# Strassen-style weight preparation in `Up.turn` and `Local.turn`: subtractions moved from GpSimd to the Vector engine, with weight splits and raw loads reordered

A Trainium2 kernel in Tile, reviewed for correctness before it was run.

## The reference

~~~python
import math
import numpy as np
import jax
import jax.numpy as jnp
from jax import lax
D_MODEL = 1024
BATCH = 1
SEQ = 1024
DEPTH = 2
EPS = 1e-6
ROPE_THETA = 10000.0
MASK_VALUE = -1e30
DN_HEADS = 4
DN_DK = 128
DN_DV = 128
DN_CONV = 4
DN_CHUNK = 64
SC_CHANNELS = 512
SC_CONV = 3
HG_HEADS = 4
HG_DK = 128
HG_DV = 128
HG_CHUNK = 64
SWA_PATTERNS = ((128, 1), (512, 4), (2048, 16))
SWA_HEADS = 4
SWA_DH = 128
FFN_HIDDEN = -(-8 * D_MODEL // (3 * 256)) * 256
DN_W = DN_HEADS * DN_DK
DN_VW = DN_HEADS * DN_DV
AB_SPLITS = (2 * DN_W + DN_VW, DN_VW, DN_HEADS, DN_HEADS, SC_CHANNELS, SC_CHANNELS, SC_CHANNELS)
AB_IN = sum(AB_SPLITS)
AB_OUT = DN_VW + SC_CHANNELS
HG_W = HG_HEADS * HG_DK
HG_VW = HG_HEADS * HG_DV
SWA_W = len(SWA_PATTERNS) * SWA_HEADS * SWA_DH
CD_SPLITS = (HG_W, HG_W, HG_VW, HG_VW, SWA_W, SWA_W, SWA_W)
CD_IN = sum(CD_SPLITS)
CD_OUT = HG_VW + SWA_HEADS * SWA_DH
N_EVEN = (DEPTH + 1) // 2
N_ODD = DEPTH // 2
kernel_name = 'hybrid_deltanet_shortconv_hgrn2_dilated_swa'
def rms_norm(x, g):
    xf = x.astype(jnp.float32)
    y = xf * lax.rsqrt(jnp.mean(xf * xf, axis=-1, keepdims=True) + EPS)
    return (y * g.astype(jnp.float32)).astype(x.dtype)
def l2_normalize(x):
    xf = x.astype(jnp.float32)
    return xf * lax.rsqrt(jnp.sum(xf * xf, axis=-1, keepdims=True) + EPS)
def split_cols(a, sizes):
    return jnp.split(a, [int(s) for s in np.cumsum(sizes)[:-1]], axis=-1)
def causal_depthwise_conv(x, w):
    width = w.shape[0]
    t = x.shape[1]
    xp = jnp.pad(x, ((0, 0), (width - 1, 0), (0, 0)))
    return sum(xp[:, j:j + t] * w[j] for j in range(width))
def masked_exp(mask, logits):
    return jnp.where(mask, jnp.exp(jnp.where(mask, logits, 0.0)), 0.0)
def rope(x, pos):
    dh = x.shape[-1]
    half = dh // 2
    inv_freq = ROPE_THETA ** (-jnp.arange(half, dtype=jnp.float32) * 2.0 / dh)
    ang = pos.astype(jnp.float32)[:, None] * inv_freq[None, :]
    shape = (1, x.shape[1]) + (1,) * (x.ndim - 3) + (half,)
    cos = jnp.cos(ang).reshape(shape)
    sin = jnp.sin(ang).reshape(shape)
    xf = x.astype(jnp.float32)
    x1, x2 = xf[..., :half], xf[..., half:]
    return jnp.concatenate([x1 * cos - x2 * sin, x1 * sin + x2 * cos], axis=-1).astype(x.dtype)
def to_chunks(a, c):
    b, t = a.shape[:2]
    a = a.reshape((b, t // c, c) + a.shape[2:])
    return jnp.moveaxis(jnp.moveaxis(a, 1, 0), 2, 3)
def from_chunks(a):
    a = jnp.moveaxis(jnp.moveaxis(a, 3, 2), 0, 1)
    n_b, n, c, h, d = a.shape
    return a.reshape(n_b, n * c, h, d)
def gated_delta_rule(q, k, v, g, beta):
    f32 = jnp.float32
    b, t, h, dk = q.shape
    dv = v.shape[-1]
    c = DN_CHUNK
    q, k, v = (to_chunks(a.astype(f32), c) for a in (q, k, v))
    gc = jnp.cumsum(to_chunks(g.astype(f32), c), axis=-1)
    bt = to_chunks(beta.astype(f32), c)
    causal = jnp.tril(jnp.ones((c, c), bool))
    decay = masked_exp(causal, gc[..., :, None] - gc[..., None, :])
    kk = jnp.einsum('nbhcd,nbhsd->nbhcs', k, k)
    a_strict = jnp.where(jnp.eye(c, dtype=bool), 0.0, bt[..., None] * kk * decay)
    rhs = jnp.concatenate([v * bt[..., None], k * (bt * jnp.exp(gc))[..., None]], axis=-1)
    sol = lax.linalg.triangular_solve(a_strict + jnp.eye(c, dtype=f32), rhs,
                                      left_side=True, lower=True, unit_diagonal=True)
    u_base, w = sol[..., :dv], sol[..., dv:]
    qk = jnp.einsum('nbhcd,nbhsd->nbhcs', q, k) * decay
    q_dec = q * jnp.exp(gc)[..., None]
    k_dec = k * jnp.exp(gc[..., -1:] - gc)[..., None]
    g_tot = jnp.exp(gc[..., -1])
    def step(state, inp):
        u_b, w_c, qk_c, qd_c, kd_c, gt_c = inp
        u = u_b - jnp.einsum('bhcd,bhde->bhce', w_c, state)
        o = jnp.einsum('bhcd,bhde->bhce', qd_c, state) + jnp.einsum('bhcs,bhse->bhce', qk_c, u)
        state = state * gt_c[..., None, None] + jnp.einsum('bhcd,bhce->bhde', kd_c, u)
        return state, o
    s0 = jnp.zeros((b, h, dk, dv), f32)
    _, o = lax.scan(step, s0, (u_base, w, qk, q_dec, k_dec, g_tot))
    return from_chunks(o)
def hgrn2_recurrence(q, k, v, log_f):
    f32 = jnp.float32
    b, t, h, dk = q.shape
    dv = v.shape[-1]
    c = HG_CHUNK
    q, k, v, lf = (to_chunks(a.astype(f32), c) for a in (q, k, v, log_f))
    bcum = jnp.cumsum(lf, axis=3)
    causal = jnp.tril(jnp.ones((c, c), bool))[:, :, None]
    def step(state, inp):
        q_c, k_c, v_c, b_c = inp
        decay = masked_exp(causal, b_c[:, :, :, None, :] - b_c[:, :, None, :, :])
        attn = jnp.einsum('bhtsd,bhsd->bhts', decay * q_c[:, :, :, None, :], k_c)
        o = (jnp.einsum('bhts,bhse->bhte', attn, v_c)
             + jnp.einsum('bhtd,bhde->bhte', q_c * jnp.exp(b_c), state))
        b_last = b_c[:, :, -1:, :]
        state = (state * jnp.exp(b_last[:, :, 0, :, None])
                 + jnp.einsum('bhsd,bhse->bhde', k_c * jnp.exp(b_last - b_c), v_c))
        return state, o
    s0 = jnp.zeros((b, h, dk, dv), f32)
    _, o = lax.scan(step, s0, (q, k, v, bcum))
    return from_chunks(o)
def dilated_window_attention(q, k, v, window, dilation):
    f32 = jnp.float32
    b, t, h, dh = q.shape
    span = window // dilation
    length = t // dilation
    nb = -(-length // span)
    pad = nb * span - length
    def blocks(a):
        a = a.astype(f32).reshape(b, length, dilation, h, dh).transpose(0, 2, 3, 1, 4)
        a = jnp.pad(a, ((0, 0), (0, 0), (0, 0), (0, pad), (0, 0)))
        return a.reshape(b, dilation, h, nb, span, dh)
    def with_prev(a):
        prev = jnp.pad(a, ((0, 0), (0, 0), (0, 0), (1, 0), (0, 0), (0, 0)))[:, :, :, :-1]
        return jnp.concatenate([prev, a], axis=4)
    qb = blocks(q)
    kb = with_prev(blocks(k))
    vb = with_prev(blocks(v))
    s = jnp.einsum('brhnqd,brhnkd->brhnqk', qb, kb) * (dh ** -0.5)
    qi = jnp.arange(span)[:, None]
    kj = jnp.arange(2 * span)[None, :]
    dist = qi + span - kj
    in_range = jnp.arange(nb)[:, None, None] * span + kj - span >= 0
    valid = (dist >= 0) & (dist <= span) & in_range
    s = jnp.where(valid, s, MASK_VALUE)
    m = jnp.max(s, axis=-1, keepdims=True)
    p = jnp.where(valid, jnp.exp(s - m), 0.0)
    l = jnp.sum(p, axis=-1, keepdims=True)
    o = jnp.einsum('brhnqk,brhnkd->brhnqd', p / l, vb)
    lse = (m + jnp.log(l))[..., 0]
    o = o.reshape(b, dilation, h, nb * span, dh)[:, :, :, :length].transpose(0, 3, 1, 2, 4).reshape(b, t, h, dh)
    lse = lse.reshape(b, dilation, h, nb * span)[..., :length].transpose(0, 3, 1, 2).reshape(b, t, h)
    return o, lse
def mixer_ab(h, w_in, conv_w, a_log, dt_bias, norm_g, sc_conv_w, w_out):
    f32 = jnp.float32
    b, t, _ = h.shape
    qkv, z, beta_raw, alpha_raw, gate_b, gate_c, sc_in = split_cols(h @ w_in, AB_SPLITS)
    qkv = jax.nn.silu(causal_depthwise_conv(qkv, conv_w))
    q, k, v = split_cols(qkv, (DN_W, DN_W, DN_VW))
    q = l2_normalize(q.reshape(b, t, DN_HEADS, DN_DK)) * (DN_DK ** -0.5)
    k = l2_normalize(k.reshape(b, t, DN_HEADS, DN_DK))
    v = v.reshape(b, t, DN_HEADS, DN_DV)
    beta = jax.nn.sigmoid(beta_raw.astype(f32))
    g = -jnp.exp(a_log.astype(f32)) * jax.nn.softplus(alpha_raw.astype(f32) + dt_bias.astype(f32))
    o_a = gated_delta_rule(q, k, v, g, beta)
    o_a = (rms_norm(o_a, norm_g) * jax.nn.silu(z.reshape(b, t, DN_HEADS, DN_DV))).reshape(b, t, DN_VW)
    o_b = gate_b * causal_depthwise_conv(gate_c * sc_in, sc_conv_w)
    return jnp.concatenate([o_a.astype(h.dtype), o_b.astype(h.dtype)], axis=-1) @ w_out
def mixer_cd(h, w_in, lower_bound, norm_g, w_out):
    f32 = jnp.float32
    b, t, _ = h.shape
    hq, hf, hi, hg, sq, sk, sv = split_cols(h @ w_in, CD_SPLITS)
    lb = lower_bound.astype(f32)
    hf = hf.astype(f32)
    f_gate = lb + (1.0 - lb) * jax.nn.sigmoid(hf)
    log_f = jnp.log(f_gate)
    k_in = (1.0 - lb) * jax.nn.sigmoid(-hf)
    hgrn_heads = lambda a, d: a.reshape(b, t, HG_HEADS, d)
    o_c = hgrn2_recurrence(hgrn_heads(jax.nn.silu(hq), HG_DK), hgrn_heads(k_in, HG_DK),
                           hgrn_heads(hi, HG_DV), hgrn_heads(log_f, HG_DK))
    o_c = (rms_norm(o_c, norm_g) * jax.nn.sigmoid(hgrn_heads(hg, HG_DV).astype(f32))).reshape(b, t, HG_VW)
    n_pat = len(SWA_PATTERNS)
    pos = jnp.arange(t)
    sq = rope(sq.reshape(b, t, n_pat, SWA_HEADS, SWA_DH), pos)
    sk = rope(sk.reshape(b, t, n_pat, SWA_HEADS, SWA_DH), pos)
    sv = sv.reshape(b, t, n_pat, SWA_HEADS, SWA_DH)
    outs, lses = [], []
    for p, (window, dilation) in enumerate(SWA_PATTERNS):
        o_p, lse_p = dilated_window_attention(sq[:, :, p], sk[:, :, p], sv[:, :, p], window, dilation)
        outs.append(o_p)
        lses.append(lse_p)
    wts = jax.nn.softmax(jnp.stack(lses, axis=-1), axis=-1)
    o_d = jnp.einsum('bthpd,bthp->bthd', jnp.stack(outs, axis=3), wts).reshape(b, t, SWA_HEADS * SWA_DH)
    return jnp.concatenate([o_c.astype(h.dtype), o_d.astype(h.dtype)], axis=-1) @ w_out
def swiglu(h, w_gate, w_up, w_down):
    return (jax.nn.silu(h @ w_gate) * (h @ w_up)) @ w_down
def setup_inputs(seed: int = 0) -> dict:
    key = jax.random.key(seed)
    keys = iter(jax.random.split(key, 24))
    f32 = jnp.float32
    def dense(shape, fan_in):
        return jax.random.normal(next(keys), shape, f32) * (fan_in ** -0.5)
    def gain(shape):
        return 1.0 + 0.02 * jax.random.normal(next(keys), shape, f32)
    x = jax.random.normal(next(keys), (BATCH, SEQ, D_MODEL), f32)
    norm_mix_g = gain((DEPTH, D_MODEL))
    norm_ffn_g = gain((DEPTH, D_MODEL))
    norm_final_g = gain((D_MODEL,))
    ab_w_in = dense((N_EVEN, D_MODEL, AB_IN), D_MODEL)
    dn_conv_w = dense((N_EVEN, DN_CONV, 2 * DN_W + DN_VW), DN_CONV)
    dn_a_log = jnp.log(jax.random.uniform(next(keys), (N_EVEN, DN_HEADS), f32, 1.0, 16.0))
    dt = jnp.exp(jax.random.uniform(next(keys), (N_EVEN, DN_HEADS), f32, math.log(1e-3), math.log(1e-1)))
    dn_dt_bias = dt + jnp.log(-jnp.expm1(-dt))
    dn_norm_g = gain((N_EVEN, DN_DV))
    sc_conv_w = dense((N_EVEN, SC_CONV, SC_CHANNELS), SC_CONV)
    ab_w_out = dense((N_EVEN, AB_OUT, D_MODEL), AB_OUT)
    cd_w_in = dense((N_ODD, D_MODEL, CD_IN), D_MODEL)
    hg_lower_bounds = 0.1 * jax.random.normal(next(keys), (N_ODD, HG_W), f32)
    hg_norm_g = gain((N_ODD, HG_DV))
    cd_w_out = dense((N_ODD, CD_OUT, D_MODEL), CD_OUT)
    ffn_w_gate = dense((DEPTH, D_MODEL, FFN_HIDDEN), D_MODEL)
    ffn_w_up = dense((DEPTH, D_MODEL, FFN_HIDDEN), D_MODEL)
    ffn_w_down = dense((DEPTH, FFN_HIDDEN, D_MODEL), FFN_HIDDEN)
    return {'x': x, 'norm_mix_g': norm_mix_g, 'norm_ffn_g': norm_ffn_g, 'norm_final_g': norm_final_g,
            'ab_w_in': ab_w_in, 'dn_conv_w': dn_conv_w, 'dn_a_log': dn_a_log, 'dn_dt_bias': dn_dt_bias,
            'dn_norm_g': dn_norm_g, 'sc_conv_w': sc_conv_w, 'ab_w_out': ab_w_out,
            'cd_w_in': cd_w_in, 'hg_lower_bounds': hg_lower_bounds, 'hg_norm_g': hg_norm_g,
            'cd_w_out': cd_w_out, 'ffn_w_gate': ffn_w_gate, 'ffn_w_up': ffn_w_up, 'ffn_w_down': ffn_w_down}
def reference(x, norm_mix_g, norm_ffn_g, norm_final_g, ab_w_in, dn_conv_w, dn_a_log, dn_dt_bias,
              dn_norm_g, sc_conv_w, ab_w_out, cd_w_in, hg_lower_bounds, hg_norm_g, cd_w_out,
              ffn_w_gate, ffn_w_up, ffn_w_down):
    sm = jax.nn.softmax(hg_lower_bounds.astype(jnp.float32), axis=0)
    lower_bounds = jnp.cumsum(sm, axis=0) - sm[0]
    h = x
    for layer in range(DEPTH):
        i = layer // 2
        hn = rms_norm(h, norm_mix_g[layer])
        if layer % 2 == 0:
            h = h + mixer_ab(hn, ab_w_in[i], dn_conv_w[i], dn_a_log[i], dn_dt_bias[i], dn_norm_g[i],
                             sc_conv_w[i], ab_w_out[i])
        else:
            h = h + mixer_cd(hn, cd_w_in[i], lower_bounds[i], hg_norm_g[i], cd_w_out[i])
        hn = rms_norm(h, norm_ffn_g[layer])
        h = h + swiglu(hn, ffn_w_gate[layer], ffn_w_up[layer], ffn_w_down[layer])
    return rms_norm(h, norm_final_g)
_drawn_inputs = setup_inputs
def setup_inputs(seed=0):
    import zlib
    import numpy as np
    out = dict(_drawn_inputs(seed))
    spreads = {}
    factors = {'norm_ffn_g': 3.262, 'norm_final_g': 2.998, 'dn_norm_g': 7.178, 'hg_norm_g': 8.0}
    for name, (base, spread) in spreads.items():
        noise = np.random.default_rng([zlib.crc32(name.encode()), seed]).standard_normal(out[name].shape)
        drawn = base * np.exp(spread * noise) if base else spread * noise
        out[name] = jnp.asarray(drawn.astype(out[name].dtype))
    for name, factor in factors.items():
        out[name] = (out[name] * factor).astype(out[name].dtype)
    return out
~~~

## The kernel before

This version passed the check below.

Parts that the change does not touch are left out, as marked.

~~~python
from contextlib import ExitStack
import numpy as np
import concourse.bass as bass
import concourse.tile as tile
from concourse import mybir
from concourse._compat import with_exitstack
F32 = mybir.dt.float32
F32R = mybir.dt.float32r
I32 = mybir.dt.int32
AF = mybir.ActivationFunctionType
ALU = mybir.AluOpType
PSUM = bass.MemoryType.PSUM
DRAM = bass.MemoryType.DRAM
MULT, ADD, SUB, MAX, MIN = ALU.mult, ALU.add, ALU.subtract, ALU.max, ALU.min
P = 128
T_LEN = 1024
DM = 1024
KT = DM // P
NH = 2
HT = 512
ALL = slice(0, HT)
EPS = 1e-6
NEG = -1e30
NF = 22
KH = KT // 2
ND = 4 * (NF // 2) * P
SB = 256
PAIRS = [(None, h) for h in range(4)] + [(p, h) for p in (1, 2, 0) for h in range(4)]
VGROUPS = ((8, 2), (10, 2), (40, 4), (44, 4), (48, 4))
R_MIX, R_FFN, R_FIN, R_CONV, R_SC, R_DNG, R_HGG, R_LB, R_ADT, R_END = 0, 16, 32, 40, 88, 100, 101, 102, 106, 114
C_ID, C_DIA, C_SEL, C_SWA, C_SW2, C_TRI, C_DM, C_RM, C_END = 0, 128, 160, 168, 424, 552, 680, 808, 1320
LV_SMALL = (1, 2, 4, 8, 16)
CX = 3 * P + P + 96
# ... lines 34 to 39 left out
W_AT = weight_chunks()
@with_exitstack
def hybrid_trunk_kernel(ctx: ExitStack, tc: tile.TileContext, x_t, w_all, w_down, w_ba, vecs, c_f, c_i, c_rope, out):
    nc = tc.nc
    V, S, G, T = nc.vector, nc.scalar, nc.gpsimd, nc.tensor
    dma = nc.sync.dma_start
    def pool(name, side="left", space=None):
# ... lines 47 to 51 left out
        return tc.tile_pool(name=name, bufs=1, **kw)
# ... lines 53 to 57 left out
    cf = const.tile([P, C_TRI], F32, name="cf")
    ci = const.tile([P, 5, 32], I32, name="ci")
    vec = const.tile([P, R_END], F32, name="vec")
# ... lines 61 to 65 left out
    onesn = const.tile([P, 32], F32, name="onesn")
    V.memset(onesn, 1.0 / DM)
    mhalf = const.tile([P, 16], F32, name="mhalf")
    const.tile([P, 48], F32, name="pad")
    V.memset(mhalf, -0.5)
    def psg():
        return ps.tile([P, HT], F32, tag="g", name="psg", bufs=2)
    def psu():
        return ps.tile([P, HT], F32, tag="u", name="psu", bufs=3)
    def psm():
        return ps.tile([P, HT], F32, tag="m", name="psm", bufs=3)
# ... lines 77 to 79 left out
    def unit():
        return ring.tile([P, 2, DM], F32R, tag="w", name="w", bufs=4)
    def wload(*names, ahead=0, halves=False):
        us = []
        for n in names:
            us.append(unit())
            raw = ring.tile([P, DM], F32, tag="raw", name="raw", bufs=2)
# ... lines 87 to 112 left out
    def quarter(pool_=None, name="hn"):
        p, n = (hnp, 8) if pool_ is None else (pool_, 6)
        return tuple(p.tile([P, KH, HT], F32R, tag="hn", name=name + "hl"[z], bufs=n) for z in range(2))
    hd = [[dr.tile([P, KT, HT], F32, name=f"hd{j}{i}") for i in range(NH)] for j in range(3)]
    cat = [[dr.tile([KT, P, HT], F32, name=f"cat{i}{j}") for j in range(NH)] for i in range(2)]
    class Trunk:
# ... lines 119 to 124 left out
        def tmp(self, tag, shape=(HT,), bufs=1, dt=F32):
            return self.p.tile([P] + list(shape), dt, tag=tag, name=tag, bufs=bufs)
        def begin(self, half, src, ds=range(KT)):
            self.h[half] = [self.hp.tile([P, KH, HT], F32, tag=f"h{half}{i}", name=f"h{half}{i}", bufs=1)
# ... lines 129 to 217 left out
    class Up:
        def __init__(self, layer, left):
            self.layer, self.left, self.n = layer, left, 0
            self.hid = dr.tile([NH, NF, P, HT], F32, name=f"hid{layer}")
            self.ts = dr.tile([4, NF // 2, P, HT], F32, name=f"ts{layer}")
            self.sums_d = dr.tile([4, P, ND], F32, name=f"sd{layer}")
            self.tiles, self.mid, self.blocks, self.block = {}, {}, 0, None
            self.units = {f: {} for f in range(NF)}
            self.x, self.y, self.z, self.u2, self.g1, self.c22 = {}, {}, {}, {}, {}, {}
            self.snaps = self.right = None
            self.late, self.lead, self.lead_w = [], [], []
        def source(self, kind, f):
            return w_all[W_AT[kind, self.layer, f]]
        def raw(self, kind, f, spare=False):
            t = self.left.tile([P, DM], F32, tag="spare", name="raw", bufs=1) if spare else \
                ring.tile([P, DM], F32, tag="raw", name="raw", bufs=2)
            dma(t, self.source(kind, f))
            return t
        def take(self):
            self.n += 1
            i = self.n - 9
            return self.right.tile([P, 2, DM], F32R, tag=f"w{i % 6}", name="w", bufs=1) if i >= 0 and i % 6 < 2 else unit()
        def part(self, f, src, left, right, later=None, u=None):
            u = u or self.take()
            c = slice(0 if left else HT, DM)
# ... lines 243 to 253 left out
        def sums(self, a, b):
            s = self.left.tile([P, DM], F32, tag="s", name="ws", bufs=1)
# ... lines 256 to 261 left out
        def part_a(self, f, a):
            self.part(f, a, "a11", "a12")
        def part_b(self, f, s):
            self.part(f, s, "s2", "s1")
        def part_c(self, f, b):
            self.part(f, b, "s3", "a22")
        def part_d(self, f, a):
            self.part(f, a, None, "s4")
        def prod(self, o, f, name, b, first=True, last=True, ks=range(KH), late=False):
            w = self.units[f][name]
# ... lines 272 to 289 left out
        def scratch(self, name):
            return self.snaps.tile([P, HT], F32, tag="kl", name=name, bufs=6)
# ... lines 292 to 294 left out
        def kept(self, left, name):
            if left:
                return self.scratch(name)
            return self.right.tile([P, HT], F32, tag="kr", name=name, bufs=2)
        def p6(self, f, t2):
            self.prod(self.x[f], f, "s2", t2, first=False)
            s = self.u2[f] = self.kept(f < 3, "u2")
            S.copy(s, self.x[f])
        def p7(self, f, t3):
            self.prod(self.x[f], f, "s3", t3, first=False)
        def add22(self, f):
            c = self.c22[f] = self.kept(f >= 3, "c22")
            S.copy(c, self.x[f])
            V.tensor_tensor(c, c, self.z[f], op=ADD)
        def hidden(self):
            return self.right.tile([P, HT], F32, tag="hid", name="hid", bufs=4)
        def end21(self, f, t4):
            x = self.x.pop(f)
            self.prod(x, f, "a22", t4, first=False)
            h = self.first.pop() if self.first else self.hidden()
            V.tensor_tensor(h, self.g1.pop(f), x, op=MULT)
            dma(self.hid[0, f], h)
            self.tiles[f] = [h]
        def end12(self, f, b22):
            z = self.z.pop(f)
            self.prod(z, f, "s4", b22, first=False)
            del self.units[f]
            h = self.hidden()
            V.tensor_tensor(h, self.u2.pop(f), z, op=ADD)
            S.activation(h, h, AF.Silu)
            G.tensor_tensor(h, h, self.c22.pop(f), op=MULT)
# ... lines 326 to 350 left out
        def block_load(self):
            if self.blocks < ND // SB:
                c = slice(self.blocks * SB, (self.blocks + 1) * SB)
                a = self.right.tile([P, 4, SB], F32, tag="sd", name="sd", bufs=1)
# ... lines 355 to 357 left out
        def block_sums(self):
            if self.block:
# ... lines 360 to 365 left out
                self.block = None
        def prepared(self, f, src, left, right, u=None):
            todo = []
            self.part(f, src, left, right, todo.append, u)
            return todo[0]
        def run(self, tr, row, b11, b21, hx, close, left, right):
            E = mybir.EngineType
# ... lines 373 to 426 left out
        def last_pair(self, b11, b21, b22, t1, t2, t3, t4, hx):
            f = NF - 1
            raws = []
            def spare():
                return self.left.tile([P, DM], F32, tag="spare", name="raw", bufs=1)
            def other():
                return self.left.tile([P, DM], F32, tag="s", name="raw", bufs=1)
            def turn():
                return ring.tile([P, DM], F32, tag="raw", name="raw", bufs=2)
# ... lines 436 to 439 left out
            def operand(p=None):
                raw, n = raws.pop(0)
                q = (p or hnp).tile([P, KH, HT], F32R, tag="hn", name="hidq", bufs=6 if p else 8)
# ... lines 443 to 496 left out
        def turn(self, tr, row, b11, b21, hx, close, left, right):
            def sub(eng, dst, x, y):
                eng.tensor_tensor(dst, x, y, op=SUB)
            xa = hx.tile([P, 2, DM], F32, tag="hn", name="xa", bufs=6)
            xu = hx.tile([P, 2, DM], F32R, tag="hn", name="xu", bufs=6)
            for i, kind in enumerate("gu"):
                dma(xa[:, i, :], self.source(kind, 1))
            ga, sa = xa[:, 0, :], xa[:, 1, :]
            w2 = self.raw("g", 2, True)
            u0, g0 = (ring.tile([P, DM], F32, tag="raw", name="raw", bufs=2) for _ in range(2))
            dma(g0, self.source("g", 0))
            dma(u0, self.source("u", 0))
            V.tensor_tensor(sa[:, HT:], sa[:, :HT], sa[:, HT:], op=ADD)
            sub(V, sa[:, :HT], sa[:, HT:], ga[:, :HT])
            split(xu[:, 0, :], xu[:, 1, :], sa)
            self.named(1, xu, "s2", "s1")
            self.part_a(0, g0)
            self.part_a(1, ga)
            self.part_a(2, w2)
            s = self.sums(g0, u0)
            sub(G, u0[:, :HT], g0[:, :HT], u0[:, :HT])
            sub(G, g0[:, HT:], g0[:, HT:], s[:, :HT])
            low = self.prepared(0, s, "s2", "s1")
            self.p1(0, b11)
            low()
            parts = tr.sums(1)
            y = self.y[0] = psg()
# ... lines 524 to 538 left out
            def comb(t, dst, x, y, between=lambda: None):
                for c in (lo, hi):
                    sub(V, dst[:, c, :], x[:, c, :], y[:, c, :])
                    high(t, dst, (c,))
                    if c is lo:
                        between()
            def high(t, src, cs=(lo, hi)):
                for c in cs:
                    S.copy(t[0][:, c, :], src[:, c, :])
            def rest(t, src):
                for c in (lo, hi):
                    sub(V, t[1][:, c, :], src[:, c, :], t[0][:, c, :].bitcast(F32))
            tr.scale(1, row, pb, (0,))
            g = [self.snap(0)]
            low = self.prepared(0, u0, "s3", "a22")
            s = self.left.tile([P, DM], F32, tag="s", name="ws", bufs=1)
            sub(G, s[:, HT:], ga[:, HT:], sa[:, :HT])
            tr.scale(1, row, pb, (1, 2, 3))
            comb(t1, a0, a1, a0)
            low()
            u1 = self.raw("u", 1)
            tr.scale(1, row, pb, range(KH, KT))
            low = self.prepared(0, g0, None, "s4")
            low()
            u2 = self.raw("u", 2)
            sub(G, u1[:, :HT], ga[:, :HT], u1[:, :HT])
            rest(t1, a0)
            self.p5(0, t1, psm())
            self.p5(1, t1, psm())
            g.append(self.snap(1))
            comb(t2, a0, b1, a0)
            rest(t2, a0)
            self.add11(0, g[0])
            g.append(self.snap(2))
            high(b22, b1)
            V.tensor_tensor(sa[:, HT:], u2[:, :HT], u2[:, HT:], op=ADD)
            sub(V, sa[:, :HT], sa[:, HT:], w2[:, :HT])
            low = self.prepared(2, sa, "s2", "s1")
            sub(G, w2[:, HT:], w2[:, HT:], sa[:, :HT])
            sub(G, u2[:, :HT], w2[:, :HT], u2[:, :HT])
            self.p6(0, t2)
            comb(t3, a1, b1, a1, low)
            self.p6(1, t2)
            rest(t3, a1)
            self.p5(2, t1, psg())
            low = self.prepared(1, u1, "s3", "a22")
            self.p6(2, t2)
            comb(t4, b0, b0, a0, low)
            rest(t4, b0)
            rest(b22, b1)
            close()
            self.right = right("up")
            us = [self.take()]
            self.block_load()
            self.first = [self.hidden()]
            self.p7(0, t3)
            self.add22(0)
            us.append(self.take())
            self.right.tile([P, 32], F32, name="pad")
            self.p7(1, t3)
            self.add22(1)
            self.add11(1, g[1])
            self.gate11(0)
            self.gate11(1)
            low = self.prepared(1, s, None, "s4", us[0])
            low()
            low = self.prepared(2, u2, "s3", "a22", us[1])
            low()
            self.add11(2, g[2])
            self.part(2, w2, None, "s4")
            a, b = self.raw("g", 3), self.raw("u", 3)
            low = self.prepared(3, a, "a11", "a12")
            self.end(0, t4, b22)
            low()
            s = self.sums(a, b)
            self.w3 = a, b, s
            self.gate11(2)
            self.end(1, t4, b22)
            return b22, t3, t4
    class Local(Up):
        def __init__(self, left):
            self.left, self.n = left, 0
            self.qk = {k: dr.tile([2 if k[0] is not None else 4, P, T_LEN], F32, name=f"qk{i}")
                       for i, k in enumerate(PAIRS)}
            self.b12 = dr.tile([P, KH, HT], F32, name="b12")
            self.units = {f: {} for f in range(len(PAIRS) + 1)}
            self.x, self.y, self.z, self.u2, self.g1, self.c22 = {}, {}, {}, {}, {}, {}
            self.snaps = self.right = None
            self.adds, self.stores, self.decays = [], [], {}
        def source(self, kind, f):
            p, h = PAIRS[f]
            base = (4, 0) if p is None else (16 + p * 4, 28 + p * 4)
            return w_all[W_AT["cd", base["gu".index(kind)] + h]]
        def take(self):
            self.n += 1
            if self.n >= 9 and (self.n - 9) % 5 == 0:
                return self.right.tile([P, 2, DM], F32R, tag="w", name="w", bufs=1)
            return unit()
        def kept(self, left, name):
            return self.scratch(name)
        def out(self, f, i, half, tile):
            d = self.qk[PAIRS[f]][i, :, half * HT:(half + 1) * HT]
            self.stores.append(lambda: dma(d, tile))
# ... lines 642 to 648 left out
        def silu2(self, f, half, d, x):
            th = self.right.tile([P, HT], F32, tag="sw", name="th", bufs=2)
# ... lines 651 to 665 left out
        def decay(self, f, step):
# ... lines 667 to 681 left out
            elif step == 3:
                y, c = self.scratch("dy"), self.right.tile([P, HT], F32, tag="c", name="c", bufs=2)
# ... lines 684 to 701 left out
        def rope(self, f, i, half, src):
            r = (None, 4, 16)[PAIRS[f][0]]
            t = slice(half * HT, (half + 1) * HT)
            sw = self.right.tile([P, HT], F32, tag="sw", name="sw", bufs=2)
# ... lines 706 to 710 left out
            def add():
                z = self.right.tile([P, HT], F32, tag="z", name="z", bufs=3)
# ... lines 713 to 719 left out
        def copy22(self, f):
            c = self.c22[f] = self.right.tile([P, HT], F32, tag="c", name="c", bufs=2)
# ... lines 722 to 747 left out
        def end21(self, f, t4):
            self.prod(self.x[f], f, "a22", t4, first=False)
        def rope21(self, f):
            x = self.x.pop(f)
            if self.turned(f):
                self.rope(f, 1, 0, x)
            else:
                z = self.right.tile([P, HT], F32, tag="z", name="z", bufs=3)
                self.silu2(f, 0, z, x)
        def end12(self, f, b22):
            self.prod(self.z[f], f, "s4", b22, first=False)
            del self.units[f]
        def add12(self, f):
            h, z = self.u2.pop(f), self.z[f]
            if self.turned(f):
                V.tensor_tensor(z, z, h, op=ADD)
# ... lines 764 to 771 left out
        def run(self, tr, row, b11, b21, hx, close, left, right):
            self.early(hx)
            E = mybir.EngineType
# ... lines 775 to 797 left out
        def pair(self, f, last, b11, b21, b22, t1, t2, t3, t4):
# ... lines 799 to 805 left out
            else:
                raws = [self.left.tile([P, DM], F32, tag="spare", name="raw", bufs=1),
                        ring.tile([P, DM], F32, tag="raw", name="raw", bufs=2)]
# ... lines 809 to 845 left out
            else:
                self.back = [ring.tile([P, DM], F32, tag="raw", name="raw", bufs=2) for _ in range(2)]
                for i, raw in enumerate(self.back):
                    dma(raw.rearrange("p (k t) -> p k t", k=2), self.b12[:, 2 * i:2 * i + 2, :])
            if f == 3:
                self.bounds()
            self.store()
            self.p7(f, t3)
        def early(self, hx):
            def sub(eng, dst, x, y):
                eng.tensor_tensor(dst, x, y, op=SUB)
            xa = hx.tile([P, 2, DM], F32, tag="hn", name="xa", bufs=6)
            xu = hx.tile([P, 2, DM], F32R, tag="hn", name="xu", bufs=6)
            u0, g0 = (ring.tile([P, DM], F32, tag="raw", name="raw", bufs=2) for _ in range(2))
            dma(g0, self.source("g", 0))
            for i, kind in enumerate("gu"):
                dma(xa[:, i, :], self.source(kind, 1))
            dma(u0, self.source("u", 0))
            w2 = self.raw("g", 2, True)
            ga, sa = xa[:, 0, :], xa[:, 1, :]
            self.part_a(0, g0)
            low1 = self.prepared(1, ga, "a11", "a12")
            V.tensor_tensor(sa[:, HT:], sa[:, :HT], sa[:, HT:], op=ADD)
            sub(V, sa[:, :HT], sa[:, HT:], ga[:, :HT])
            split(xu[:, 0, :], xu[:, 1, :], sa)
            self.named(1, xu, "s2", "s1")
            low2 = self.prepared(2, w2, "a11", "a12")
            s = self.sums(g0, u0)
            sub(G, u0[:, :HT], g0[:, :HT], u0[:, :HT])
            sub(G, g0[:, HT:], g0[:, HT:], s[:, :HT])
            low = self.prepared(0, s, "s2", "s1")
            self.begun = ga, sa, w2, u0, g0, (low1, low, low2)
        def turn(self, tr, row, b11, b21, hx, close, left, right):
            def sub(eng, dst, x, y):
                eng.tensor_tensor(dst, x, y, op=SUB)
            ga, sa, w2, u0, g0, lows = self.begun
            self.p1(0, b11)
            parts = tr.sums(1)
            y = self.y[0] = psg()
            self.prod(y, 0, "a12", b21, last=False, ks=(0,))
            dg = tr.inverse(*parts)
            lows[0]()
            self.prod(y, 0, "a12", b21, first=False, ks=(1, 2, 3))
            pb = tr.spread(dg)
            tr.scale(1, row, pb, (0,))
            lows[2]()
            self.p1(1, b11)
            self.p2(1, b21, psg())
            self.p1(2, b11)
            self.p2(2, b21, psm())
            tr.short.close()
            self.snaps = left("snaps")
            (a0, b0), (a1, b1) = tr.h[0], tr.h[1]
            lo, hi = slice(0, 2), slice(2, 4)
            t1, b22 = quarter(name="t1"), quarter(name="b22")
            t2, t3, t4 = quarter(hx, "t2"), quarter(hx, "t3"), quarter(hx, "t4")
            self.t12 = t1, t2
            def comb(t, dst, x, y, between=lambda: None):
                for c in (lo, hi):
                    sub(V, dst[:, c, :], x[:, c, :], y[:, c, :])
                    high(t, dst, (c,))
                    if c is lo:
                        between()
            def high(t, src, cs=(lo, hi)):
                for c in cs:
                    S.copy(t[0][:, c, :], src[:, c, :])
            def rest(t, src):
                for c in (lo, hi):
                    sub(V, t[1][:, c, :], src[:, c, :], t[0][:, c, :].bitcast(F32))
            g = [self.snap(0)]
            low = self.prepared(0, u0, "s3", "a22")
            s = self.left.tile([P, DM], F32, tag="s", name="ws", bufs=1)
            sub(G, s[:, HT:], ga[:, HT:], sa[:, :HT])
            tr.scale(1, row, pb, (1, 2, 3))
            dma(self.b12, a1)
            comb(t1, a0, a1, a0)
            lows[1]()
            rest(t1, a0)
            low()
            u1 = self.raw("u", 1)
            tr.scale(1, row, pb, range(KH, KT))
            low = self.prepared(0, g0, None, "s4")
            low()
            u2 = self.raw("u", 2)
            sub(G, u1[:, :HT], ga[:, :HT], u1[:, :HT])
            self.p5(0, t1, psm())
            self.p5(1, t1, psm())
            g.append(self.snap(1))
            comb(t2, a0, b1, a0)
            rest(t2, a0)
            self.add11(0)
            g.append(self.snap(2))
            high(b22, b1)
            V.tensor_tensor(sa[:, HT:], u2[:, :HT], u2[:, HT:], op=ADD)
            sub(V, sa[:, :HT], sa[:, HT:], w2[:, :HT])
            low = self.prepared(2, sa, "s2", "s1")
            sub(G, w2[:, HT:], w2[:, HT:], sa[:, :HT])
            sub(G, u2[:, :HT], w2[:, :HT], u2[:, :HT])
            self.p6(0, t2)
            comb(t3, a1, b1, a1, low)
            self.p6(1, t2)
            rest(t3, a1)
            self.p5(2, t1, psg())
            low = self.prepared(1, u1, "s3", "a22")
            self.p6(2, t2)
            comb(t4, b0, b0, a0, low)
            rest(t4, b0)
            rest(b22, b1)
            close()
            self.right = right("local")
            us = self.take()
            self.right.tile([P, 8], F32, name="pad")
            self.lb, self.omlb = (self.right.tile([P, 4], F32, name=n) for n in ("lb", "omlb"))
            self.lbe = self.right.tile([P, 8], F32, name="lbe")
            self.rmask = self.right.tile([P, HT], F32, name="rmask")
            self.table = self.right.tile([P, 2, T_LEN], F32, name="rope")
            dma(self.table, c_rope)
            dma(self.rmask, c_f[:, C_RM:C_END])
            self.p7(0, t3)
            self.copy22(0)
            self.add22(0)
            self.p7(1, t3)
            self.copy22(1)
            self.add22(1)
            self.add11(1)
            low = self.prepared(1, s, None, "s4", us)
            low()
            self.add11(2)
            a = self.raw("g", 3)
            self.end21(0, t4)
            self.rope21(0)
            self.part(2, u2, "s3", "a22")
            b = self.raw("u", 3)
            self.end12(0, b22)
            self.add12(0)
            self.part(2, w2, None, "s4")
            self.end21(1, t4)
            self.rope21(1)
            self.part(3, a, "a11", "a12")
            self.end12(1, b22)
            self.add12(1)
            self.s = self.sums(a, b)
            while self.stores or self.adds:
                self.flush()
            self.p7(2, t3)
            self.a, self.b = a, b
            return b22, t3, t4
    def down(layer, up, tr, hx, hr, src, step, after):
        NK = NF // 2
        places = iter("hhxxxx" "hhhhxx" "hhxxxx" "hhhhxx" "hhxxxx" "xxhhhh")
        x = [up.bank, psm(), psm(), psm()]
        z = [psg(), psg(), psu(), psu()]
        def weights(src, n):
            w = unit()
            raw = ring.tile([P, DM], F32, tag="raw", name="raw", bufs=2)
            dma(raw[:, 0:n], src)
            split(w[:, 0, 0:n], w[:, 1, 0:n], raw[:, 0:n])
            return w
        def operand(src, i):
            n = min(2, NK - 2 * i)
            p, b = (hx, 6) if next(places) == "x" else (hnp, 8)
            q = p.tile([P, KH, HT], F32R, tag="hn", name="hidq", bufs=b)
            raw = hr.tile([P, 2, HT], F32, tag="hr", name="hr", bufs=2)
            dma(raw[:, 0:n], src[2 * i:2 * i + n].rearrange("f p t -> p f t"))
            split(q[:, 0:n, :], q[:, 2:2 + n, :], raw[:, 0:n])
            return q
        def add(half, d, o, cols=ALL, done=True):
            h = tr.at(half, d)[:, cols]
            with tc.high_priority(offset=100):
                V.tensor_tensor(h, h, o[:, cols], op=ADD)
            if done:
                after(half, d, cols)
        def last(part, d):
            a, b = slice(0, HT // 2), slice(HT // 2, HT)
            with tc.manual_schedule(engines={mybir.EngineType.PE, mybir.EngineType.DVE}):
                oa, ob = psu(), psm()
                part(oa, range(NK), a)
                add(1, d, oa, a)
                part(ob, range(3), b)
                parts = tr.sums(1, a)
                part(ob, range(3, 5), b)
                r = tr.inverse(*parts)
                part(ob, range(5, 8), b)
                pb = tr.spread(r)
                part(ob, range(8, NK), b)
                scaled(1, a, pb, ((0, 2),))
                add(1, d, ob, b)
# ... lines 1033 to 1053 left out
        for n, (w_src, _, banks, new, then) in enumerate(products):
# ... lines 1055 to 1062 left out
            for q in range(4):
                def part(o, ks, cols=ALL, first=new):
                    for k in ks:
                        w, c = at(q * NK + k)
# ... lines 1067 to 1072 left out
                if (layer, n, q) == (1, len(products) - 1, 3):
                    last(lambda o, ks, cols: part(o, ks, cols, True), q)
                    continue
                if (n, q) == (0, 0):
                    ops[1] += [operand(products[1][1], i) for i in range(2)]
                elif (n, q) == (len(products) - 1, 1):
                    part(banks[q], range(3))
                    step(0, rms.pop())
                    part(banks[q], range(3, NK))
                else:
                    part(banks[q], range(NK))
                if n < 4 and q % 2 == 0:
                    tr.load(n // 2, src[n // 2], range(n % 2 * KH + q, n % 2 * KH + q + 2))
# ... lines 1086 to 1091 left out
    def out_proj(name, cat_d, tr, src, order, half, hp, ahead=None):
        qs = {}
        for i, k in enumerate(order):
# ... lines 1095 to 1097 left out
            if tag == "m" or not (layer and half):
                f = hp.tile([P, HT], F32, tag="m", name="cin", bufs=4 - layer)
            elif tag in ("t", "oc"):
                f = hp.tile([P, HT], F32, tag=tag, name="cin", bufs=1)
            else:
                f = hp.tile([P, 4, P], F32, tag=tag, name="cin", bufs=3 if tag == "e4" else 1)
# ... lines 1104 to 1136 left out
    def mixer_ab(hn, rb, hp, tr, first, later, second, close, wba, steps):
        scr_n = dr.tile([4, 32, 32, 32], F32, name="scr_n")
        scr_y = dr.tile([4, 32, 32, 32], F32, name="scr_y")
        scr_c = dr.tile([8, P, 4, CX], F32, name="scr_c")
        scr_k = dr.tile([8, P, 4, P], F32, name="scr_k")
        scr_d = dr.tile([4, 8, P], F32, name="scr_d")
        scr_z = dr.tile([NH, P, 4, HT], F32, name="scr_z")
# ... lines 1144 to 1146 left out
        masks = fp.tile([P, 2, P], F32, name="masks")
        dma(masks.rearrange("p a b -> p (a b)"), c_f[:, C_TRI:C_RM])
        tri, turn = masks[:, 0, :], masks[:, 1, :]
        ones = fp.tile([P, P], F32, name="ones")
        V.memset(ones, 1.0)
        wqk, wvz = first
        def lead(o, half, carry=None):
            xp = fp.tile([P, 3 + HT], F32, tag="xp", name="xp", bufs=3)
# ... lines 1155 to 1168 left out
        def ba_take(half, o):
            bat = fp.tile([P, HT], F32, tag="bat", name="bat", bufs=1)
# ... lines 1171 to 1228 left out
        with ExitStack() as es:
# ... lines 1230 to 1234 left out
            sca = {n: keep.tile([P, 8, 4], F32, name="s_" + n) for n in sc_names}
            na = keep.tile([P, 4], F32, name="na")
            bat = ba_take(1, ob)
            def scalars():
                with ExitStack() as e2:
                    bp = e2.enter_context(pool("bap", side="right"))
                    ba = bp.tile([P, 8, 8], F32, name="ba")
                    ba_rows(1, bat)
                    V.tensor_copy(ba, sums[:, 0:64].rearrange("p (c e) -> p c e", c=8))
                    t1, t2, t3, t4 = (bp.tile([P, 8, 4], F32, name=f"bt{i}") for i in range(4))
# ... lines 1245 to 1274 left out
                    gct = fp.tile([P, HT], F32, tag="bat", name="gct", bufs=1)[0:32, 0:P]
# ... lines 1276 to 1283 left out
            def z_gate(h, half, w, o=None):
                o = o or proj(w, hn[half])
                sz = fil.tile([P, HT], F32, tag="zs", name="zs", bufs=2)
                V.scalar_tensor_tensor(sz, o, 0.5, rb[half], op0=MULT, op1=MULT)
                th = fil.tile([P, HT], F32, tag="zt", name="zt", bufs=2)
# ... lines 1289 to 1291 left out
            def short_conv(tick):
# ... lines 1293 to 1302 left out
                for hh in range(2):
                    wb = wload(("abg", 2 * hh), ("abg", 2 * hh + 1))
                    w = w or wgated(0)
                    for i in range(2):
                        h = 2 * hh + i
                        cs = fil.tile([P, 2 + T_LEN], F32, tag="cs", name="cs", bufs=1)
                        G.memset(cs[:, 0:2], 0.0)
                        for half in range(NH):
                            oc = ticked(wk(w, 0), half)
                            t = fil.tile([P, HT], F32, tag="zt", name="gct", bufs=2)
# ... lines 1313 to 1317 left out
                            a = fil.tile([P, HT], F32, tag="zs", name="sca", bufs=2)
# ... lines 1319 to 1329 left out
                            t = fil.tile([P, HT], F32, tag="zt", name="obt", bufs=2)
# ... lines 1331 to 1335 left out
            if True:
                ap_ = ea.enter_context(pool("apool", side="right"))
                def at(tag, shape=(HT,), bufs=2, p=ap_):
                    return p.tile([P] + list(shape), F32, tag=tag, name=tag, bufs=bufs)
# ... lines 1340 to 1437 left out
            def inverses():
# ... lines 1439 to 1441 left out
                yd = yx.tile([P, 32, 32], F32, name="yd")
                xd = yx.tile([P, 32, 32], F32, name="xd")
                xp_ = es.enter_context(pool("chunks", side="right"))
                def load_al(c):
                    if c < 8:
                        als[c] = xp_.tile([P, 4, 96], F32, tag="al", name="al", bufs=3)
                        dma(als[c], scr_c[c, :, :, 4 * P:])
                def load_cx(c):
                    if c < 8:
                        cxs[c] = xp_.tile([P, 4, 4 * P], F32, tag="cxb", name="cxb", bufs=3)
                        dma(cxs[c], scr_c[c, :, :, 0:4 * P])
                with ExitStack() as e2:
                    sp = e2.enter_context(pool("subst"))
                    m = sp.tile([P, 32, 32], F32, name="subm")
                    y = sp.tile([P, 32, 32], F32, name="suby")
                    tp = sp.tile([P, 256], F32, name="subt")
                    rkt = sp.tile([32, P], F32, name="rkt")
                    rkb = sp.tile([P, 32], F32, name="rkb")
# ... lines 1460 to 1482 left out
                    for i in range(2):
                        yts.append(xp_.tile([P, 4, P], F32, name=f"yt{i}"))
                        G.memset(yts[i], 0.0)
                        x64s.append(xp_.tile([64, 4, 64], F32, name=f"x64{i}"))
# ... lines 1487 to 1491 left out
            def delta(yd, xd, load_al, load_cx):
# ... lines 1493 to 1495 left out
                def bt(tag, shape=None, bufs=2):
                    return bp.tile([P] + (shape or [4, P]), F32, tag=tag, name=tag, bufs=bufs)
# ... lines 1498 to 1536 left out
                def level3(c, lv):
# ... lines 1538 to 1542 left out
                    z2 = z2s[c] = bp.tile([64, 4, 64], F32, tag="z2", name="z2", bufs=1)
# ... lines 1544 to 1565 left out
                def values(c):
                    r = rhs.pop(c) if c else cxs[c][:, :, P:2 * P]
                    pu = psm()
                    for h in range(4):
                        T.matmul(pu[:, h * P:(h + 1) * P], ys[c][:, h, :], r[:, h, :], start=True, stop=True)
                    u2 = None
                    if c < 7:
                        u2 = bt("u2", bufs=1)
                        V.tensor_tensor(u2, v4(pu), hb(sca["cu"][:, c, :]), op=MULT)
                    u = bt("u", bufs=1)
                    S.copy(u, v4(pu))
                    uu[c] = u, u2
                def state(c):
                    cx, sp_, u2 = cxs[c], sts[c], uu[c][1]
                    p2 = psm()
                    for h in range(4):
                        T.matmul(p2[:, h * P:(h + 1) * P], cx[:, h, 0:P], u2[:, h, :], start=True, stop=True)
                    sn = sts[c + 1] = bt("st")
                    if c:
# ... lines 1585 to 1672 left out
    def mixer_cd(hn, hp, qkd, wv):
        catd = cat[1]
        scr_v = dr.tile([3, T_LEN, HT], F32, name="scr_v")
        scr_o = dr.tile([4, 2, T_LEN, 132], F32, name="scr_o")
        scr_g = dr.tile([NH, 4, P, HT], F32, name="scr_g")
        SCALE = P ** -0.5
        with ExitStack() as es:
            def tl(tag, shape=(HT,), bufs=1):
                return wp.tile([P] + list(shape), F32, tag=tag, name=tag, bufs=bufs)
            def hl(tag, shape=(HT,), bufs=1):
                return hp.tile([P] + list(shape), F32, tag=tag, name=tag, bufs=bufs)
# ... lines 1684 to 1861 left out
            def swa_v(p, tick):
                w = wload(*(("cd", 40 + p * 4 + i) for i in range(4)))
                v = [u.rearrange("p z (k e) -> p z k e", k=2) for u in w]
                def part(o, tt, ks):
                    t = slice(tt % 4 * P, tt % 4 * P + P)
                    mm3(o, [(hk(hn[tt // 4], 0, k)[:, t], hk(hn[tt // 4], 1, k)[:, t], v[k // 2][:, 0, k % 2],
# ... lines 1868 to 1872 left out
                for tts in ((0, 1, 2), (3,), (4,), (5, 6, 7)):
                    os_ = [psu() for _ in tts]
                    for ks in ((range(0, 2), range(2, 4), range(4, 6), range(6, 8)) if len(tts) > 1 else (range(KT),)):
                        for tt, o in zip(tts, os_):
                            part(o, tt, ks)
                        tick(0.75 if len(tts) > 1 else 1)
                    for tt, o in zip(tts, os_):
# ... lines 1880 to 1891 left out
            def values(h, p):
# ... lines 1893 to 1896 left out
                elif p == 1:
                    s4 = sv.rearrange("(b i r) d -> i b r d", b=2, r=4)
                    v4 = vp.rearrange("i (r b) d -> i b r d", b=2)
                    for b in range(2):
                        dma(v4[:, b], s4[:, b])
                else:
                    s4 = sv.rearrange("(i j e) d -> e i j d", j=8, e=2)
                    for e in range(2):
                        for b in range(2):
                            r = (e + b) % 2 * 64
                            dma(vp[r:r + 64, b::2], s4[e][:, b::2])
                return vp
            class Attend:
# ... lines 1910 to 2130 left out
    HALVES = slice(0, HT), slice(HT, DM)
    w0, w1 = ((unit(), ring.tile([P, DM], F32, tag="raw", name="raw", bufs=2)) for _ in range(2))
# ... lines 2133 to 2141 left out
    rb = [hp.tile([P, HT], F32, name=f"rb{half}") for half in range(NH)]
# ... lines 2143 to 2159 left out
    def coming(name):
        u, raw = unit(), ring.tile([P, DM], F32, tag="raw", name="raw", bufs=2)
# ... lines 2162 to 2169 left out
    E = mybir.EngineType
# ... lines 2171 to 2181 left out
    wraw, wba = hp.tile([P, KT, 8], F32, name="wba_raw"), hp.tile([P, KT, 32], F32, name="wba")
# ... lines 2183 to 2196 left out
    ring.tile([P, 24], F32, name="pad")
# ... lines 2198 to 2331 left out
def kernel(**inputs):
# ... lines 2333 to 2337 left out
    for i, a in enumerate(laid_out({k: np.asarray(v) for k, v in inputs.items()})):
        arrays[f"in_{i}_dram"] = a
        args.append(nc.dram_tensor(f"in_{i}_dram", a.shape, mybir.dt.from_np(a.dtype), kind="ExternalInput").ap())
    args.append(nc.dram_tensor("out_0_dram", (NH, KT, P, HT), F32, kind="ExternalOutput").ap())
# ... lines 2342 to 2347 left out
~~~

## The change

The change shortens the stretch in which the second half's normalisation overlaps the first block products. Weight-combination subtractions that ran on GpSimd go to the Vector engine, those of `u2` and, in `Local.turn`, of `u1` placed nearer to the split that consumes them. In `Local.turn` the `s4` operand of block 0 is split early, so that its raw buffer frees sooner and `u2` can load ahead of `u1`. The `s3`/`a22` split of block 0 moves later, out of the way of the first `comb`.

~~~diff
--- before.py
+++ after.py
@@ -573,10 +573,9 @@
             high(b22, b1)
             V.tensor_tensor(sa[:, HT:], u2[:, :HT], u2[:, HT:], op=ADD)
             sub(V, sa[:, :HT], sa[:, HT:], w2[:, :HT])
             low = self.prepared(2, sa, "s2", "s1")
-            sub(G, w2[:, HT:], w2[:, HT:], sa[:, :HT])
-            sub(G, u2[:, :HT], w2[:, :HT], u2[:, :HT])
+            sub(V, w2[:, HT:], w2[:, HT:], sa[:, :HT])
             self.p6(0, t2)
             comb(t3, a1, b1, a1, low)
             self.p6(1, t2)
             rest(t3, a1)
@@ -601,8 +600,9 @@
             self.gate11(0)
             self.gate11(1)
             low = self.prepared(1, s, None, "s4", us[0])
             low()
+            sub(V, u2[:, :HT], w2[:, :HT], u2[:, :HT])
             low = self.prepared(2, u2, "s3", "a22", us[1])
             low()
             self.add11(2, g[2])
             self.part(2, w2, None, "s4")
@@ -880,16 +880,18 @@
                 eng.tensor_tensor(dst, x, y, op=SUB)
             ga, sa, w2, u0, g0, lows = self.begun
             self.p1(0, b11)
             parts = tr.sums(1)
+            lows[0]()
             y = self.y[0] = psg()
             self.prod(y, 0, "a12", b21, last=False, ks=(0,))
             dg = tr.inverse(*parts)
-            lows[0]()
             self.prod(y, 0, "a12", b21, first=False, ks=(1, 2, 3))
             pb = tr.spread(dg)
             tr.scale(1, row, pb, (0,))
             lows[2]()
+            self.part(0, g0, None, "s4")
+            u2 = self.raw("u", 2)
             self.p1(1, b11)
             self.p2(1, b21, psg())
             self.p1(2, b11)
             self.p2(2, b21, psm())
@@ -912,41 +914,37 @@
             def rest(t, src):
                 for c in (lo, hi):
                     sub(V, t[1][:, c, :], src[:, c, :], t[0][:, c, :].bitcast(F32))
             g = [self.snap(0)]
-            low = self.prepared(0, u0, "s3", "a22")
             s = self.left.tile([P, DM], F32, tag="s", name="ws", bufs=1)
             sub(G, s[:, HT:], ga[:, HT:], sa[:, :HT])
             tr.scale(1, row, pb, (1, 2, 3))
             dma(self.b12, a1)
             comb(t1, a0, a1, a0)
+            low = self.prepared(0, u0, "s3", "a22")
             lows[1]()
             rest(t1, a0)
-            low()
-            u1 = self.raw("u", 1)
             tr.scale(1, row, pb, range(KH, KT))
-            low = self.prepared(0, g0, None, "s4")
-            low()
-            u2 = self.raw("u", 2)
-            sub(G, u1[:, :HT], ga[:, :HT], u1[:, :HT])
             self.p5(0, t1, psm())
             self.p5(1, t1, psm())
             g.append(self.snap(1))
             comb(t2, a0, b1, a0)
             rest(t2, a0)
+            low()
+            u1 = self.raw("u", 1)
             self.add11(0)
             g.append(self.snap(2))
             high(b22, b1)
             V.tensor_tensor(sa[:, HT:], u2[:, :HT], u2[:, HT:], op=ADD)
             sub(V, sa[:, :HT], sa[:, HT:], w2[:, :HT])
             low = self.prepared(2, sa, "s2", "s1")
-            sub(G, w2[:, HT:], w2[:, HT:], sa[:, :HT])
-            sub(G, u2[:, :HT], w2[:, :HT], u2[:, :HT])
+            sub(V, w2[:, HT:], w2[:, HT:], sa[:, :HT])
             self.p6(0, t2)
             comb(t3, a1, b1, a1, low)
             self.p6(1, t2)
             rest(t3, a1)
             self.p5(2, t1, psg())
+            sub(V, u1[:, :HT], ga[:, :HT], u1[:, :HT])
             low = self.prepared(1, u1, "s3", "a22")
             self.p6(2, t2)
             comb(t4, b0, b0, a0, low)
             rest(t4, b0)
@@ -973,8 +971,9 @@
             self.add11(2)
             a = self.raw("g", 3)
             self.end21(0, t4)
             self.rope21(0)
+            sub(V, u2[:, :HT], w2[:, :HT], u2[:, :HT])
             self.part(2, u2, "s3", "a22")
             b = self.raw("u", 3)
             self.end12(0, b22)
             self.add12(0)
~~~

## The check

The check is the build for the chip, then a run in the instruction-level simulator with its race detector on. The run must end, and the outputs must be finite and agree with the reference within bounds. The ways it can end:

A. it passes
B. a data race: two accesses to the same memory (SBUF, PSUM or DRAM) that nothing orders, a PSUM bank conflict among them
C. a semaphore race: a wait that different increments can meet, or an increment or clear that is not ordered with a wait and can change what the wait sees
D. deadlock or hang: instructions wait on each other for ever, whether the build finds the cycle, the simulator stops, or the run times out
E. NaN or inf turns up in an output or on the way
F. wrong values: finite, but they differ from the reference by more than the check allows
G. a read of memory that was never written or still holds another tile's data, or an access out of bounds
H. the build refuses the kernel: no space, an operand or instruction that the hardware rules do not allow, or a check of the builder such as low-precision accumulation
I. the chip stops the program with an error

## The review, before the run

The largest risk is a cycle over ring slots in `Local.turn`, where the order of first writes changed for two tags.

**Tag "raw", two slots.** `early` fills both with `g0` and `u0`.
- The next first write is now `u2`, then `u1`; before it was `u1`, then `u2`.
- `u2` needs one slot. `g0` has its last access in `self.part(0, g0, None, "s4")`, directly above `u2 = self.raw("u", 2)`.
- `u1` follows `low()`, the last reader of `u0`.
- `a = self.raw("g", 3)` then takes the slot of `u1`, whose low half runs inside `comb(t4, ...)`. `b` follows `part(2, u2, ...)`.
- No load waits on a later instruction.

**Tag "w", four slots.** `early` takes #1 f0 a11/a12, #2 f1 a11/a12, #3 f2 a11/a12 and #4 f0 s2/s1.
- #5, now f0 s4, reuses #1. Its readers `p1(0, b11)` and both parts of `prod(y, 0, "a12", ...)` come earlier.
- #6, now f0 s3/a22, reuses #2 after `p1(1)` and `p2(1)`, also earlier.
- #7 (`sa`) follows `p2(2)`. #8 (`u1`) reuses #4 after `p5(0)` and `p6(0)`.
- The `take` count is unchanged: n = 5 to 8 inside `turn`, and n = 9 at `us = self.take()`, after `self.right` exists. Blocks 5 and 6 only swap contents, and both live until the block 0 tail.

**Fixed engine order.** Matrix-engine order does not change, because only splits, subtractions and loads moved. PSUM allocation order is therefore the same.
- The low half of `part(0, g0)` waits for its high copy, which waits for `prod(y, ...)`. That product precedes `tr.spread(dg)` and needs nothing later from the Vector engine.
- `sub(V, u1...)` waits for the `u1` load, which waits for `low()` on `u0`, which waits for the end of `p2(1)`. All are earlier.
- The `b12` store now queues behind the `u2` load. That load waits only for `g0`, so `comb(t3, a1, b1, a1, low)` still gets its release of `a1`.

**The six `hx` slots.** `xa`, `xu` and the pairs t2, t3 and t4 make eight tiles, so t4 needs `xa` and `xu` released. The last reads of `xa` are the new `sub(V, w2[:, HT:], ...)` and, in `Local`, `sub(V, u1[:, :HT], ga[:, :HT], ...)`. Both stand before `comb(t4, ...)`. `xu` is last read by `p6(1, t2)`, also before. Placing the `u1` subtraction after `comb(t4)` could have closed a cycle; here it does not.

**Buffer `s`, one slot.** The GpSimd write of the new `s` still waits for `lows[1]()`, which is traced after it, as in the passing version. The Vector overwrite of `sa[:, :HT]` follows that GpSimd read and lies after `lows[1]()`, so no cycle arises.

**Values.**
- `w2[:, :HT]` is never overwritten; only its right half changes. The late `sub(V, u2[:, :HT], w2[:, :HT], ...)` therefore still computes a11 − a21, and it precedes the `u2` split in both classes.
- The `sa` sum reads the original `u2` before that subtraction.
- `g0`'s right half was already reduced in `early`, so the early s4 split reads the final value.
- `ga` is never modified. `w2` stays alive in `left` until `part(2, w2, None, "s4")`.

**Races.** The Trainium skill, "VectorE: DVE Perf Modes", says that consecutive Vector instructions alone do not make a read after write safe. These operands are all tracked tiles, so the generated waits cover the new Vector-to-Vector pairs. Partition starts are all 0, so its hang over unequal quadrants does not apply.

**Legality and space.** No tile is added or enlarged. The operands are fp32 SBUF tensors in a subtraction form already used on the Vector engine. In-place use is element for element.

The place that deserves the least trust is the reordered `g0`/`u0`/`u2`/`u1` stretch of `Local.turn`, because hidden helper code fixes which engine does each half split.

Chances: A 0.89, B 0.01, C 0.01, D 0.05, E 0.005, F 0.015, G 0.01, H 0.005, I 0.005.

Forecast: A

## The result

The version passed the check.

## An earlier try

An earlier version of this change deadlocked:

~~~text
DeadlockException: Deadlock detected!
Tile raw_5060 (needed by I-5061, InstDMACopy from kernel.py::234) is waiting for a slot of tag 'spare' of pool 'sums' (bufs=1); all of that tag's slots are held by raw_4617.
Tile raw_4957 (needed by I-4958, InstDMACopy from kernel.py::234) is waiting for a slot of tag 'raw' (without tag= or offset=, a tile's tag is its name) of pool 'ring' (bufs=2); all of that tag's slots are held by raw_4781, raw_4955.
Tile t4l_4756 (needed by I-4898, InstTensorTensor from kernel.py::499) is waiting for a slot of tag 'hn' of pool 'hx' (bufs=6); all of that tag's slots are held by t2h_4751, t2l_4752, t3h_4753, t3l_4754, t4h_4755, xa_4613.
If the tiles on a line above must be live at the same time, raise bufs= for their tag or give some of them another tag.
  line 2341, in kernel: with _tile.TileContext(nc) as tc:
~~~

From that version to this one:

~~~diff
--- before.py
+++ after.py
@@ -568,18 +568,19 @@
             g.append(self.snap(1))
             comb(t2, a0, b1, a0)
             rest(t2, a0)
             self.add11(0, g[0])
             g.append(self.snap(2))
             high(b22, b1)
             V.tensor_tensor(sa[:, HT:], u2[:, :HT], u2[:, HT:], op=ADD)
             sub(V, sa[:, :HT], sa[:, HT:], w2[:, :HT])
             low = self.prepared(2, sa, "s2", "s1")
+            sub(V, w2[:, HT:], w2[:, HT:], sa[:, :HT])
             self.p6(0, t2)
             comb(t3, a1, b1, a1, low)
             self.p6(1, t2)
             rest(t3, a1)
             self.p5(2, t1, psg())
             low = self.prepared(1, u1, "s3", "a22")
             self.p6(2, t2)
             comb(t4, b0, b0, a0, low)
             rest(t4, b0)
@@ -594,19 +595,18 @@
             us.append(self.take())
             self.right.tile([P, 32], F32, name="pad")
             self.p7(1, t3)
             self.add22(1)
             self.add11(1, g[1])
             self.gate11(0)
             self.gate11(1)
             low = self.prepared(1, s, None, "s4", us[0])
             low()
-            sub(V, w2[:, HT:], w2[:, HT:], sa[:, :HT])
             sub(V, u2[:, :HT], w2[:, :HT], u2[:, :HT])
             low = self.prepared(2, u2, "s3", "a22", us[1])
             low()
             self.add11(2, g[2])
             self.part(2, w2, None, "s4")
             a, b = self.raw("g", 3), self.raw("u", 3)
             low = self.prepared(3, a, "a11", "a12")
             self.end(0, t4, b22)
             low()
@@ -931,24 +931,25 @@
             rest(t2, a0)
             low()
             u1 = self.raw("u", 1)
             self.add11(0)
             g.append(self.snap(2))
             high(b22, b1)
             V.tensor_tensor(sa[:, HT:], u2[:, :HT], u2[:, HT:], op=ADD)
             sub(V, sa[:, :HT], sa[:, HT:], w2[:, :HT])
             low = self.prepared(2, sa, "s2", "s1")
-            sub(G, u1[:, :HT], ga[:, :HT], u1[:, :HT])
+            sub(V, w2[:, HT:], w2[:, HT:], sa[:, :HT])
             self.p6(0, t2)
             comb(t3, a1, b1, a1, low)
             self.p6(1, t2)
             rest(t3, a1)
             self.p5(2, t1, psg())
+            sub(V, u1[:, :HT], ga[:, :HT], u1[:, :HT])
             low = self.prepared(1, u1, "s3", "a22")
             self.p6(2, t2)
             comb(t4, b0, b0, a0, low)
             rest(t4, b0)
             rest(b22, b1)
             close()
             self.right = right("local")
             us = self.take()
             self.right.tile([P, 8], F32, name="pad")
@@ -965,19 +966,18 @@
             self.copy22(1)
             self.add22(1)
             self.add11(1)
             low = self.prepared(1, s, None, "s4", us)
             low()
             self.add11(2)
             a = self.raw("g", 3)
             self.end21(0, t4)
             self.rope21(0)
-            sub(V, w2[:, HT:], w2[:, HT:], sa[:, :HT])
             sub(V, u2[:, :HT], w2[:, :HT], u2[:, :HT])
             self.part(2, u2, "s3", "a22")
             b = self.raw("u", 3)
             self.end12(0, b22)
             self.add12(0)
             self.part(2, w2, None, "s4")
             self.end21(1, t4)
             self.rope21(1)
             self.part(3, a, "a11", "a12")
~~~

## Which parts matter

Each of these was run through the same check:

- the change without its part at lines 577 to 578 (from `sub(G, w2[:, HT:], w2[:, HT:], sa[:, :HT])`) of the kernel before: gave wrong values ("output 0 (1, 1024, 1024): relative error 5.692e-01 (under 2e-2 is asked for); farthest at (0, 178, 836): -0.5035541653633118 for 9.069011688232422")
- the change without its part at lines 605 to 884 (from `low = self.prepared(2, u2, "s3", "a22", us[1])`) of the kernel before: read memory that it had not written, or went out of bounds ("RuntimeError: Attempt to read data for sbuf tensor w_9280 (id: 1074) accessed memory that's potentially conflicting with /   - w_9162 (line 81, id: 1060)")

## Why

The evidence decides three places. The rest follows from the printed order.

**The `hx` slots.** Tag "hn" of that pool has `bufs=6`. `xa`, `xu` and the halves of `t2`, `t3` and `t4` make eight tiles. With the halves of `t2` and `t3` still held, as the deadlock report lists them, `t4` can only take the slots of `xu` and `xa`. `sa` and `ga` are views of `xa`, and every reader of either view keeps its slot.

The earlier try shows the slip. There `sub(V, w2[:, HT:], w2[:, HT:], sa[:, :HT])` stood after `close()` in `Up.turn`. In code order the waiter comes first: `rest(t4, b0)` makes the first write of `t4l` through the `sub` at line 499. The reader that kept `xa` held came later on the same Vector engine. So `t4l` waited for `xa`, and `xa` waited for an instruction behind the waiter.

The report lists `xa_4613` among the six holders next to `t4h_4755`. Its waits on "spare" and "raw" read as consequences: both are loads through `raw` (line 234), and the tiles that hold those slots have users behind the stuck Vector instruction.

Now the `w2` subtraction stands directly after `low = self.prepared(2, sa, "s2", "s1")`. The last use of `xa` in `Up.turn` is the low half of that split, run inside `comb(t3, a1, b1, a1, low)`. In `Local.turn` it is `sub(V, u1[:, :HT], ga[:, :HT], u1[:, :HT])`. All of these precede `comb(t4, b0, b0, a0, low)`. The `u2` subtraction reads only `w2` and `u2`, so it may stand after `close()`.

**One subtraction for each operand.** In `Up.turn` the early GpSimd update of `u2` is removed and a Vector one is placed before `low = self.prepared(2, u2, "s3", "a22", us[1])`. The run without the part at lines 577 to 578 kept both. The left half of `u2` then became w2 − (w2 − u2), which is the original `u2` up to rounding. That run ended with relative error 5.692e-01, so moving the line works only because the old one goes.

The late subtraction is still right because the left half of `w2` is never overwritten, and because `V.tensor_tensor(sa[:, HT:], u2[:, :HT], u2[:, HT:], op=ADD)` has already read the original `u2`.

**The deferred low half.** In `Local.turn`, `lows[0]()` moved ahead of `y = self.y[0] = psg()`. The run without the part at lines 605 to 884 dropped the new call while the old one stayed deleted, and it read bytes of `w_9280` that still belonged to `w_9162`. That part also dropped the `u2` subtraction in `Up.turn`, but `u2` had been loaded, so that omission explains no stale read. `lows[0]` is the low half of `prepared(1, ga, "a11", "a12")`; without it `p1(1, b11)` has an unwritten operand. That it is exactly this product is read from the code, since the message names no trip.

**The raw ring.** In `Local.turn`, `u2` now takes its slot before `u1`. `self.part(0, g0, None, "s4")` ends the use of `g0` just above the `u2` load, and `low()` on `u0` stands just above the `u1` load. Each load waits only for earlier instructions. No run shown varies this pair alone.

**Not settled.** Most of the body of `part`, the body of `split` and the scheduling inside `run` are not printed. That Vector instructions keep code order here is inferred from the deadlock. No run isolates the early split of `g0`, or shows whether the moves saved time.

## On a chip

A simulator pass with the race detector does not measure what the moves buy. The Trainium skill page "SBUF — State Buffer" says that a Vector instruction with two SBUF inputs contends with a GpSimd instruction that reads SBUF, and the moved subtractions are such Vector instructions beside the GpSimd work that remains. Whether that costs or saves time on a chip is not run, and nothing shown suggests different values there.

## The review in hindsight

The forecast was right, and the deciding step was the `hx` count: "t4 needs `xa` and `xu` released". It also named the slip, "Placing the `u1` subtraction after `comb(t4)` could have closed a cycle". The earlier try failed by that mechanism with the `w2` subtraction in `Up.turn`.

One statement is inexact. The review says "The last reads of `xa` are the new `sub(V, w2[:, HT:], ...)`" and, in `Local`, the `u1` one. In `Up.turn` the low half of `prepared(2, sa, "s2", "s1")` reads `sa` later, inside `comb(t3, a1, b1, a1, low)`. That also lies before `comb(t4, ...)`, so the conclusion stands.

It put the least trust in the `raw` reordering of `Local.turn`, while the deadlock of the earlier try came from the `hx` slots in `Up.turn`. It also did not stress that removing the old `u2` subtraction is as necessary as adding the new one.

## What to carry to other kernels

When an instruction moves later, list every tile it reads or writes, views included, and find the next tile of the same tag that needs that slot. If that tile's first write comes earlier on the same engine and that engine keeps code order, the move closes a cycle, as the earlier try did. When an in-place update or a deferred half is moved, check that it happens exactly once: twice gave wrong values here, and a missing call gave a read of another tile's bytes.
